# A change to a kernel

A Trainium2 kernel in Tile for eight cores. Each change is traced through the code before it is run; then its result is given, and at the end why.

## The inputs

From the reference program:

~~~python
D_MODEL = 2048
BATCH = 1
SEQ = 512
DEPTH = 1
N_META = 16
CHUNK = 128
PAD = CHUNK - N_META
A_HEADS = 8
A_DK = 64
A_DV = 2 * A_DK
Q_W = A_HEADS * 2 * A_DK
V_W = A_HEADS * A_DV
D_SSM = D_MODEL
S_HEADDIM = 64
S_HEADS = D_SSM // S_HEADDIM
S_GROUPS = 4
S_HPG = S_HEADS // S_GROUPS
S_STATE = 128
S_CONV = 4
CONV_DIM = D_SSM + 2 * S_GROUPS * S_STATE
SPLIT_SIZES = [Q_W, Q_W, V_W, V_W, D_SSM, CONV_DIM, S_HEADS, D_MODEL, D_MODEL]
P_IN = sum(SPLIT_SIZES)
SPLIT_IDX = [int(v) for v in np.cumsum(SPLIT_SIZES)[:-1]]
EPS = 1e-6
NEG = -1e30
kernel_name = 'hybrid_diffattn_ssd_gated_merge'
_first_inputs = setup_float32
_narrow_inputs = setup_float32
~~~

The reference program's inputs, by name, type and shape, before any split over the cores:

~~~text
x: bfloat16 [1, 512, 2048]
meta: bfloat16 [16, 2048]
norm_g: bfloat16 [1, 2048]
w_in: bfloat16 [1, 2048, 13344]
conv_w: bfloat16 [1, 4, 3072]
conv_b: bfloat16 [1, 3072]
dt_bias: bfloat16 [1, 32]
a_log: bfloat16 [1, 32]
d_skip: bfloat16 [1, 32]
ssm_norm_g: bfloat16 [1, 2048]
lam_q1: bfloat16 [1, 64]
lam_k1: bfloat16 [1, 64]
lam_q2: bfloat16 [1, 64]
lam_k2: bfloat16 [1, 64]
subln_g: bfloat16 [1, 128]
w_br_attn: bfloat16 [1, 1024, 2048]
w_br_ssm: bfloat16 [1, 2048, 2048]
w_out: bfloat16 [1, 2048, 2048]
final_g: bfloat16 [2048]
~~~

## The kernel

This version passes the check below. Parts that the changes do not touch are left out, as marked.

~~~python
import math
import ml_dtypes
import numpy as np
import concourse.bass as bass
import concourse.tile as tile
from concourse import mybir
F32 = mybir.dt.float32
BF = mybir.dt.bfloat16
ACT = mybir.ActivationFunctionType
ALU = mybir.AluOpType
AX = mybir.AxisListType
D = 2048
KT = 16
NT = 4
M = 16
S = 512
L = S + M
EPS = 1e-6
GROUP = [list(range(8))]
CORES = ("core_a", "core_b", "hbm")
O_Q, O_K, O_V, O_G, O_Z = 0, 1024, 2048, 3072, 4096
O_XS, O_B, O_C, O_DT = 6144, 8192, 8704, 9216
O_MA, O_MS = 9248, 11296
def input_shard_spec():
    return {
        "x": (None, CORES, None),
        "w_br_attn": (None, None, CORES),
        "w_br_ssm": (None, None, CORES),
        "w_out": (None, None, CORES),
        "final_g": (CORES,),
        "ssm_norm_g": (None, CORES),
        "dt_bias": (None, CORES),
        "a_log": (None, CORES),
        "d_skip": (None, CORES),
    }
def _tables():
# ... lines 37 to 39 left out
    tri_gt = (i[:, None] > i[None, :]).astype(np.float32)
    neg = np.where(i[None, :] > i[:, None], np.float32(-1e30), np.float32(0))
    ones = np.ones((128, 128), np.float32)
    mm = np.zeros((128, 128), np.float32)
    mm[:M] = 1.0
    consts = np.concatenate([ident, tri_le, tri_gt, neg, ones, mm], axis=1).astype(ml_dtypes.bfloat16)
    j = np.arange(L)
    alibi = np.zeros((8, 2, L), np.float32)
# ... lines 48 to 52 left out
def kernel(tc, ins, outs):
    nc = tc.nc
    V, A, G, T, SY = nc.vector, nc.scalar, nc.gpsimd, nc.tensor, nc.sync
# ... lines 56 to 64 left out
    with ExitStack() as es:
        cp = es.enter_context(tc.tile_pool(name="cp", bufs=1))
        wp = es.enter_context(tc.tile_pool(name="wp", bufs=2))
        pp = es.enter_context(tc.tile_pool(name="pp", bufs=2, space=bass.MemoryType.PSUM))
        pt = es.enter_context(tc.tile_pool(name="pt", bufs=2, space=bass.MemoryType.PSUM))
        ps = es.enter_context(tc.tile_pool(name="ps", bufs=2, space=bass.MemoryType.PSUM))
        pm = es.enter_context(tc.tile_pool(name="pm", bufs=1, space=bass.MemoryType.PSUM))
        py_ = es.enter_context(tc.tile_pool(name="py", bufs=1, space=bass.MemoryType.PSUM))
        grpv = nc.vector.partition_id() // 2
        wz = cp.tile([128, 128], BF, name="wz")
        G.memset(wz[:], 0.0)
        kT = [cp.tile([128, L], BF, name=f"kT{m}") for m in range(2)]
        for m in range(2):
            G.memset(kT[m][64 * (1 - m):64 * (1 - m) + 64, :], 0.0)
        uC = cp.tile([128, KT, S], BF, name="uC", tag="uC")
        scr = cp.tile([128, KT * 512], BF, name="scr", tag="w_m")
        xs_ = scr[:, 0:D]
        xa2a = scr[:, D:2 * D].rearrange("p (r c) -> p r c", r=8)
        xm_ = cp.tile([128, D], BF, name="xm", tag="w_ba")
        xm = xm_[0:M, :]
        identt = cp.tile([128, 128], BF, name="identt")
        ident = identt[:]
        con = cp.tile([128, 640], BF, name="con")
        tri_le, tri_gt = con[:, 0:128], con[:, 128:256]
        neg, ones, mmask = con[:, 256:384], con[:, 384:512], con[:, 512:513]
        rows = cp.tile([19, 128], BF, name="rows")
        rcv = cp.tile([5, 384], BF, name="rcv")
        cw, cb_ = ins["conv_w"], ins["conv_b"]
        xo = pid * 256
        bco = grp * 128 + par * 512
        def wsrc(off, n, k0=0, k1=KT):
            return w_in[0, k0 * 128:k1 * 128, bass.ds(off, n)].rearrange("(k p) c -> p k c", p=128)
        def wload(t_, off, n, k0=0, k1=KT):
            SY.dma_start(out=t_[:, k0:k1, :], in_=wsrc(off, n, k0, k1))
        w_xs = cp.tile([128, KT, 256], BF, name="w_xs", tag="w_xs")
        w_bc = cp.tile([128, KT, 128], BF, name="w_bc")
        w_vd = cp.tile([128, KT, 132], BF, name="w_vd")
        w_kqz = cp.tile([128, 8448], BF, name="w_kqz")
# ... lines 103 to 105 left out
        w_g = cp.tile([128, KT, 128], BF, name="w_g")
        w_m = cp.tile([128, KT, 512], BF, name="w_m", tag="w_m")
        dtb = cp.tile([128, 4], BF, name="dtb")
        alog = cp.tile([128, 4], BF, name="alog")
        dsk = cp.tile([128, 2], BF, name="dsk")
        lamv = cp.tile([128, 4, 64], BF, name="lamv")
        fg = cp.tile([128, 256], BF, name="fg")
        A.dma_start(out=rows[0:16, :], in_=ins["norm_g"][0, :].rearrange("(k c) -> k c", c=128))
        SY.dma_start(out=xs_[0:64, :], in_=x[0, :, :])
        SY.dma_start(out=ident, in_=consts_d[:, 0:128])
        for k in range(0, 8, 4):
            wload(w_xs, xo + O_XS, 256, k, k + 4)
        A.dma_start(out=xs_[64:128, :], in_=x[0, :, :])
        A.dma_start(out=xm, in_=ins["meta"][:, :])
        xgate = []
        for k in range(8, 16, 4):
# ... lines 122 to 125 left out
        SY.dma_start(out=rcv[4:5, 256:384], in_=cb_[0:1, bass.ds(bco + 2048, 128)])
        wload(w_bc, bco + O_B, 128, 0, 8)
        wload(w_bc, bco + O_B, 128, 8, 16)
        xgate.append(SY.dma_start(out=con[:], in_=consts_d[:, 128:768]))
        for m in range(2):
            o = 64 * (1 - m)
# ... lines 132 to 146 left out
        def gdma(out, in_):
            gated.append(SY.dma_start(out=out, in_=in_))
# ... lines 149 to 151 left out
            gdma(out=w_m[:, i:i + 8, 0:256], in_=wsrc(pid * 256 + O_MA, 256, i, i + 8))
            gdma(out=w_m[:, i:i + 8, 256:512], in_=wsrc(pid * 256 + O_MS, 256, i, i + 8))
        wmg = gated[2:]
        w_o = cp.tile([128, 16, 256], BF, name="w_o")
        gdma(out=w_o[:], in_=ins["w_out"][0].rearrange("(k p) c -> p k c", p=128))
        gdma(out=fg[:], in_=ins["final_g"][:].unsqueeze(0).to_broadcast([128, 256]))
        xres = cp.tile([128, NT, 256], BF, name="xres")
        w_ba = cp.tile([128, 8, 256], BF, name="w_ba", tag="w_ba")
        gdma(out=w_ba[:], in_=ins["w_br_attn"][0].rearrange("(k p) c -> p k c", p=128))
        w_bs = cp.tile([128, 16, 256], BF, name="w_bs", tag="w_xs")
        gdma(out=w_bs[:], in_=ins["w_br_ssm"][0].rearrange("(k p) c -> p k c", p=128))
        ssq = cp.tile([128, 5, 2], F32, name="ssq")
        G.memset(ssq[:], 0.0)
        epst = cp.tile([128, 1], F32, name="epst")
        G.memset(epst[:], EPS)
        nhalf = cp.tile([128, 5], F32, name="nhalf")
        G.memset(nhalf[:], -0.5)
        qT = [cp.tile([128, S], BF, name=f"qT{m}") for m in range(2)]
        raw = [cp.tile([128, 3 + L], BF, name=f"raw{i}") for i in range(3)]
        xdt = [cp.tile([128, 4, 128], BF, name=f"xdt{c}") for c in range(NT)]
        prb = [cp.tile([128, 4, 128], BF, name=f"prb{c}") for c in range(NT)]
        yg_all = [cp.tile([128, 8, 258], BF, name=f"yga{t}") for t in range(NT)]
        yg_mine = cp.tile([128, NT, 258], BF, name="yg_mine")
        oa_all = [cp.tile([128, 8, 128], BF, name=f"oaa{t}") for t in range(NT)]
        oa_mine = cp.tile([128, NT, 128], BF, name="oa_mine")
        bc_all = cp.tile([128, 8, L], BF, name="bc_all")
        bct = cp.tile([128, 2, L], BF, name="bct")
        mg_mine = cp.tile([128, NT, 2, 128], BF, name="mg_mine")
        f_all = [yg_all[t][:, :, 0:257] for t in range(NT)]
        f_mine = cp.tile([128, NT, 257], BF, name="f_mine")
        with tc.manual_schedule(engines={mybir.EngineType.PE, mybir.EngineType.Pool, mybir.EngineType.DVE, mybir.EngineType.Activation}):
            uT = cp.tile([128, KT * L], BF, name="uT", tag="uT")
            um = uT[:, 0:KT * M]
            uX = uT[:, KT * M:].rearrange("p (g r k f) -> p g r k f", g=4, r=8, k=4)
            def ux(k):
                return uX[:, k // 4, :, k % 4, :]
            def ucopy(g_):
                V.tensor_copy(uC[:, 4 * g_:4 * g_ + 4, :].rearrange("p k (r f) -> p r k f", r=8), uX[:, g_])
            def umk(k):
                return um[:, k * M:(k + 1) * M]
            mg_all = [uX[:, t].rearrange("p r (c h) f -> p r c (h f)", c=2) for t in range(NT)]
            u_mine = cp.tile([128, KT, 64], BF, name="u_mine", tag="junkv")
            sq_mine = cp.tile([128, 2], F32, name="sq_mine")
            sq_all = cp.tile([128, 8, 2], F32, name="sq_all")
            cc = es.enter_context(tc.collective(replica_groups=GROUP, shared_outs=[uT[:], sq_all[:], xa2a, bc_all[:], *[y[:] for y in yg_all], *[o[:] for o in oa_all]], sems=9 + 4 * NT))
            SB, SYG, SOA, SMG, SF, SX = 0, 1, 1 + NT, 1 + 2 * NT, 2 + 3 * NT, 3 + 4 * NT
            cols = cp.tile([128, 20], F32, name="cols")
            gcol = cols[:, 0:16]
            rstd = cp.tile([128, 5], F32, name="rstd")
            ms = cp.tile([128, 5], F32, name="ms")
            def ssa(acc, xa, P_):
                ja = cp.tile([128, D // 2], BF, name="ja", tag="junk")
                A.activation(ja[0:P_], xa, ACT.Square, scale=D ** -0.5, accum_out=acc)
            rhl = cp.tile([128, 2, 5], BF, name="rhl")
            dg = cp.tile([128, 2, 5, 128], BF, name="dg", tag="tl")
            def hilo(a, b, eng):
                n = b - a
                eng.tensor_copy(rhl[:, 0, a:b], rstd[:, a:b])
                eng.tensor_tensor(rhl[:, 1, a:b], rstd[:, a:b], rhl[:, 0, a:b], ALU.subtract)
                for h_ in range(2):
                    eng.tensor_tensor(dg[:, h_, a:b, :], ident.unsqueeze(1).to_broadcast([128, n, 128]), rhl[:, h_, a:b].unsqueeze(2).to_broadcast([128, n, 128]), ALU.mult)
            pw_ = pp.tile([128, S], F32, name="pw_", tag="pp")
            for _ in range(14):
                T.matmul(pw_[:, 0:128], lhsT=wz[:], rhs=wz[:], start=True, stop=True)
            pr = pm.tile([128, 64], BF, name="pr", tag="pm")
            T.transpose(pr[:, 0:16], rows[0:16, :], ident[0:16, 0:16])
            V.tensor_copy(cols[:, 0:16], pr[:, 0:16])
            for g_ in range(4):
                pool, tag = ((pt, "pt"), (ps, "ps"))[g_ % 2]
                tp = pool.tile([128, 4, 64], BF, name="tp", tag=tag)
                for k in range(4):
                    T.transpose(tp[:, k, :], xs_[0:64, (4 * g_ + k) * 128:(4 * g_ + k + 1) * 128], ident[0:64, 0:64])
                sl = slice(4 * g_, 4 * g_ + 4)
                xe = V.tensor_tensor(u_mine[:, sl, :], tp[:], gcol[:, sl].unsqueeze(2).to_broadcast([128, 4, 64]), ALU.mult)
                for d_ in (xgate[0:1], (), xgate[1:], ())[g_]:
                    tc.add_manual_dep(d_.ins, xe.ins.name, mybir.DependencyInfo(mybir.DependencyClass.Sync, mybir.DependencyReason.DATA), reason="after the first pieces of x")
                iu = cc.remote_dma_broadcast_einops(uX[:, g_], u_mine[:, sl, :], remote_sem=cc.sems[SX + g_], repeat="R p k f -> S p R k f")
                cc.wait_inc(cc.sems[SX + g_], iu, acquire=[uX[:, g_]])
            for i in range(3):
                G.memset(raw[i][:, 0:3], 0.0)
            for m in range(2):
                o = 64 * (1 - m)
                G.memset(qT[m][o:o + 64, :], 0.0)
                G.memset(qT[m][o:o + 32, :], 1.0)
            for c in range(NT):
                G.memset(xdt[c][:], 0.0)
                G.memset(prb[c][:], 0.0)
            A.activation(wp.tile([128, 1], F32, name="warm")[:], epst[:], ACT.Tanh)
            ssa(sq_mine[:, 0:1], xs_[:, 0:1024], 128)
            V.scalar_tensor_tensor(uC[:, 14:16, :].rearrange("p k f -> p (k f)"), xs_[:, 1024:], 1.0 / D, xs_[:, 1024:], ALU.mult, ALU.mult, accum_out=sq_mine[:, 1:2])
            iq = cc.remote_dma_broadcast_einops(sq_all[:], sq_mine[:], remote_sem=cc.sems[SX + 4], repeat="R p f -> S p R f")
            cc.wait_inc(cc.sems[SX + 4], iq, acquire=[sq_all[:]])
            for g_ in range(4):
                ucopy(g_)
            def mmfull(p, w, c0):
                for k in range(KT):
                    T.matmul(p[:], lhsT=w[:, k, c0:c0 + 128], rhs=ux(k), start=k == 0, stop=k == KT - 1)
            def mmmeta(p2, w, c0):
                for k in range(KT):
                    T.matmul(p2[:, 0:M], lhsT=w[:, k, c0:c0 + 128], rhs=umk(k), start=k == 0, stop=k == KT - 1)
            pxs = [pp.tile([128, S], F32, name="p", tag="pp") for _ in range(2)]
            for g_ in range(4):
                for i in range(2):
                    for k in range(4 * g_, 4 * g_ + 4):
                        T.matmul(pxs[i][:], lhsT=w_xs[:, k, i * 128:i * 128 + 128], rhs=ux(k), start=k == 0, stop=k == KT - 1)
            tpm = pt.tile([128, 16, M], BF, name="tpm", tag="pt")
            for k in range(KT):
                T.transpose(tpm[:, k, :], xm[:, k * 128:(k + 1) * 128], ident[0:M, 0:M])
            ssa(ssq[0:M, 4, 0:1], xm[:, 0:1024], M)
            ssa(ssq[0:M, 4, 1:2], xm[:, 1024:], M)
            V.tensor_tensor(um.rearrange("p (k f) -> p k f", f=M), tpm[:], gcol.unsqueeze(2).to_broadcast([128, 16, M]), ALU.mult)
            for h_ in range(2):
                sl = slice(64 * h_, 64 * h_ + 64)
                sqv = sq_all[sl].rearrange("p (t h) f -> p t h f", h=2)
                V.scalar_tensor_tensor(ms[sl, 0:4], sqv[:, :, h_, 0], EPS, sqv[:, :, h_, 1], ALU.add, ALU.add)
            V.tensor_scalar(ms[:, 4:5], ssq[:, 4, 0:1], ssq[:, 4, 1:2], EPS, ALU.add, ALU.add)
            G.tensor_tensor(rstd[:], ms[:], nhalf[:, 0:5], ALU.pow)
            G.tensor_tensor(rstd[:, 4:5], rstd[:, 4:5], mmask, ALU.mult)
            hilo(0, 4, V)
            hilo(4, 5, V)
            rsh = cp.tile([128, 5], F32, name="rsh")
            V.tensor_scalar_mul(rsh[:], rstd[:], 0.5)
            prc = pm.tile([128, 64], BF, name="prc", tag="pm")
            for i in range(3):
                T.transpose(prc[:, 6 * i:6 * i + 5], rcv[:, i * 128:(i + 1) * 128], ident[0:5, 0:5])
            hcv = cp.tile([128, 18], F32, name="hcv")
            V.tensor_scalar_mul(hcv[:].rearrange("p (i j) -> p i j", j=6)[:, :, 0:5], prc[:, 0:18].rearrange("p (i j) -> p i j", j=6)[:, :, 0:5], 0.5)
            def cwc(i, j):
                return hcv[:, 6 * i + j:6 * i + j + 1]
            xsT = [cp.tile([128, L], BF, name=f"xsT{i}") for i in range(2)]
            bc_mine = cp.tile([128, L], BF, name="bc_mine")
            pbc = ps.tile([128, 512], F32, name="pbc", tag="ps")
            pb = py_.tile([128, 512], F32, name="pb", tag="py")
            for k in range(KT):
                T.matmul(pbc[:], lhsT=w_bc[:, k, :], rhs=ux(k), start=k == 0, stop=k == KT - 1)
                if k == 11:
                    for h_ in range(2):
                        T.matmul(pb[:], lhsT=ones, rhs=dg[:, h_, 0:4, :], start=h_ == 0, stop=h_ == 1)
            pbc2 = pm.tile([128, 512], F32, name="pbc2", tag="pm")
            mmmeta(pbc2, w_bc, 0)
            for i in range(2):
                mmmeta(pbc2[:, 32 + 32 * i:64 + 32 * i], w_xs, i * 128)
            for h_ in range(2):
                T.matmul(pbc2[:, 128:128 + M], lhsT=ones, rhs=dg[:, h_, 4, 0:M], start=h_ == 0, stop=h_ == 1)
            rb_ = cp.tile([128, S], F32, name="rb_")
            rb = rb_[:]
            rbm = cp.tile([128, M], F32, name="rbm")
            if True:
                A.copy(rb, pb[:])
                accs, ths = {}, {}
                def raw_meta(i, p2):
                    V.tensor_tensor(raw[i][:, 3:3 + M], p2[:, 0:M], rbm[:], ALU.mult)
                def raw_main(i, p):
                    V.tensor_tensor(raw[i][:, 3 + M:], p, rb, ALU.mult)
                def tap(i, j):
                    acc = accs[i]
                    V.scalar_tensor_tensor(acc[:], raw[i][:, j:j + L], cwc(i, j), acc[:], ALU.mult, ALU.add)
                def tap3(i):
                    accs[i] = wp.tile([128, L], F32, name="acc", tag="acc")
                    A.activation(accs[i][:], raw[i][:, 3:], ACT.Identity, bias=cwc(i, 4), scale=cwc(i, 3))
                def ctanh(i):
                    ths[i] = wp.tile([128, L], BF, name="th", tag="th")
                    A.activation(ths[i][:], accs[i][:], ACT.Tanh)
                def cend(i, dst):
                    return V.scalar_tensor_tensor(dst[:], ths[i][:], 1.0, accs[i][:], ALU.add, ALU.mult)
                pq = ps.tile([128, S], F32, name="pq", tag="ps")
                mmfull(pq, w_q, 0)
                def qevac(m):
                    sl = slice(64 * m, 64 * m + 64)
                    V.scalar_tensor_tensor(qT[m][sl, :], pq[sl, :], 0.125, rb[sl, :], ALU.mult, ALU.mult)
                taps = cp.tile([128, 2, L], F32, name="taps", tag="junk")
                tapz = cp.tile([128, L], F32, name="tapz", tag="junkv")
                tapb = [taps[:, 0, :], taps[:, 1, :], tapz[:]]
                def tapa(j):
                    A.activation(tapb[j], raw[0][:, j:j + L], ACT.Copy, scale=cwc(0, j))
                def tapp(j):
                    G.tensor_tensor(accs[0][:], accs[0][:], tapb[j], ALU.add)
                raw_main(0, pxs[0][:])
                V.tensor_copy(rbm[:], pbc2[:, 128:128 + M])
                raw_meta(2, pbc2)
                raw_main(2, pbc[:])
                for i in range(2):
                    raw_meta(i, pbc2[:, 32 + 32 * i:64 + 32 * i])
                mmmeta(pbc2[:, 96:128], w_k, 0)
                tap3(2)
                tap(2, 2)
                tap(2, 1)
                tap(2, 0)
                tap3(0)
                tapa(0)
                ia = cc.remote_dma_broadcast_einops(xa2a, xs_.rearrange("p (r c) -> p r c", r=8), remote_sem=cc.sems[SX + 5], rearrange="R p S c -> S p R c")
                cc.wait_inc(cc.sems[SX + 5], ia, acquire=[xa2a])
                tapp(0)
                tapa(1)
                tapp(1)
                ctanh(2)
                raw_main(1, pxs[1][:])
                tap3(1)
                tapa(2)
                bci = cend(2, bc_mine)
                for g_ in gated:
                    tc.add_manual_dep(g_.ins, bci.ins.name, mybir.DependencyInfo(mybir.DependencyClass.Sync, mybir.DependencyReason.DATA), reason="after bc")
                ib = cc.remote_dma_broadcast_einops(bc_all[:], bc_mine[:], remote_sem=cc.sems[SB], repeat="R p f -> S p R f")
                cc.wait_inc(cc.sems[SB], ib, acquire=[bc_all[:]])
                tapp(2)
                xrc = [G.tensor_copy(xres[64 * h_:64 * h_ + 64], xa2a[64 * h_:64 * h_ + 64].rearrange("p (t h) c -> p t h c", h=2)[:, :, h_, :]) for h_ in range(2)]
                for g_ in wmg:
                    tc.add_manual_dep(g_.ins, xrc[1].ins.name, mybir.DependencyInfo(mybir.DependencyClass.Sync, mybir.DependencyReason.DATA), reason="after the residual")
                ctanh(0)
                tap(1, 2)
                for m in range(2):
                    sl = slice(64 * m, 64 * m + 64)
                    V.tensor_tensor(kT[m][sl, 0:M], pbc2[sl, 96:96 + M], rbm[sl, :], ALU.mult)
                qevac(0)
                qevac(1)
                ea = cp.tile([128, 4], F32, name="ea")
                A.activation(ea[:], alog[:], ACT.Exp)
                mmf = cp.tile([128, 1], F32, name="mmf")
                V.tensor_copy(mmf[:], mmask)
                v = cp.tile([128, 5, 128], BF, name="v")
                dtr = cp.tile([128, 5, 4], F32, name="dtr")
                def vdt(b):
                    pool, tag = ((py_, "py"), (pm, "pm"), (ps, "ps"), (pp, "pp"), (py_, "py"))[b]
                    p = pool.tile([128, 512], F32, name="p", tag=tag)
                    for k in range(KT):
                        T.matmul(p[:, 0:132], lhsT=uC[:, k, (b - 1) * 128:b * 128] if b else uT[:, k * M:k * M + 128], rhs=w_vd[:, k, :], start=k == 0, stop=k == KT - 1)
                    rc = 4 if b == 0 else b - 1
                    A.activation(v[:, b, :], p[:, 0:128], ACT.Copy, scale=rstd[:, rc:rc + 1])
                    V.scalar_tensor_tensor(dtr[:, b, :], p[:, 128:132], rstd[:, rc:rc + 1], dtb[:], ALU.mult, ALU.add)
                sa = cp.tile([128, 5, 4], F32, name="sa")
                dt = cp.tile([128, 5, 4], F32, name="dt")
                dab = cp.tile([128, 5, 4], BF, name="dab")
                dst_ = cp.tile([128, 5, 4], F32, name="dst_")
                dec = cp.tile([128, 5, 4], F32, name="dec")
                dtd = cp.tile([128, 5, 4], F32, name="dtd")
                tl = cp.tile([128, NT, 4, 128], BF, name="tl", tag="tl")
                def softplus():
                    A.activation(sa[:], dtr[:], ACT.Abs)
                    A.activation(sa[:], sa[:], ACT.Exp, scale=-1.0)
                    A.activation(sa[:], sa[:], ACT.Ln, bias=1.0)
                def softplus2():
                    V.scalar_tensor_tensor(dt[:], dtr[:], 0.0, sa[:], ALU.max, ALU.add)
                    V.tensor_scalar(dt[:, 0, :], dt[:, 0, :], mmf[:], None, ALU.mult)
                    V.scalar_tensor_tensor(dab[:], dt[:], -1.0, ea[:].unsqueeze(1).to_broadcast([128, 5, 4]), ALU.mult, ALU.mult)
                def TL(c):
                    G.tensor_tensor(tl[:, c], tri_le.unsqueeze(1).to_broadcast([128, 4, 128]),
                                    dab[:, c + 1, :].unsqueeze(2).to_broadcast([128, 4, 128]), ALU.mult)
                def decays():
                    pd = pm.tile([128, 512], F32, name="pd", tag="pm")
                    T.matmul(pd[:, 0:20], lhsT=tri_gt, rhs=dab[:], start=True, stop=True)
                    T.matmul(pd[:, 32:52], lhsT=ones, rhs=dab[:], start=True, stop=True)
                    A.activation(dst_[:], pd[:, 0:20], ACT.Exp)
                    A.activation(dec[:], pd[:, 32:52], ACT.Exp)
                    V.tensor_mul(dtd[:], dt[:], dst_[:])
                prl = pt.tile([128, 64], BF, name="prl", tag="pt")
                T.transpose(prl[:, 0:19], rows[:, :], ident[0:19, 0:19])
                V.tensor_copy(cols[:, 16:19], prl[:, 16:19])
                shalf = cp.tile([128, 2], F32, name="shalf")
                V.tensor_scalar_mul(shalf[:], cols[:, 16:18], 0.5)
                sub4 = cp.tile([128, 1], F32, name="sub4")
                V.tensor_scalar_mul(sub4[:], cols[:, 18:19], 0.4)
                vdt(0)
                tap(1, 1)
                vdt(1)
                tap(1, 0)
                cend(0, xsT[0])
                vdt(2)
                ctanh(1)
                vdt(3)
                cend(1, xsT[1])
                vdt(4)
                softplus()
                pk = ps.tile([128, S], F32, name="pk", tag="ps")
                mmfull(pk, w_k, 0)
                dskf = cp.tile([128, 2], F32, name="dskf")
                V.tensor_copy(dskf[:], dsk[:])
                lp = cp.tile([128, 2, 64], F32, name="lp")
                V.tensor_mul(lp[:], lamv[:, 0:2, :], lamv[:, 2:4, :])
                ld = cp.tile([128, 2], F32, name="ld")
# ... lines 431 to 433 left out
                def kevac(m):
                    sl = slice(64 * m, 64 * m + 64)
                    V.tensor_tensor(kT[m][sl, M:], pk[sl, :], rb[sl, :], ALU.mult)
                nlam = cp.tile([128, 1], F32, name="nlam")
                g_sil = cp.tile([128, S], BF, name="g_sil")
                zy = cp.tile([128, 2, S], BF, name="zy", tag="junkv")
                gm = cp.tile([128, NT, 512], BF, name="gm", tag="junk")
                def silu_evac(p, dst):
                    h_ = wp.tile([128, L], F32, name="zh", tag="acc")
                    V.tensor_tensor(h_[:, 0:S], p[:], rb, ALU.mult)
                    th_ = wp.tile([128, L], BF, name="zt", tag="th")
                    A.activation(th_[:, 0:S], h_[:, 0:S], ACT.Tanh, scale=0.5)
                    pend.append(lambda: V.scalar_tensor_tensor(dst, th_[:, 0:S], 1.0, h_[:, 0:S], ALU.add, ALU.mult))
                def fillers():
                    for w, c0, dst in ((w_g, 0, g_sil[:]), (w_z, 0, zy[:, 0, :]), (w_z, 128, zy[:, 1, :])):
                        p = pp.tile([128, S], F32, name="p", tag="pp")
                        for k in range(KT):
                            T.matmul(p[:], lhsT=w[:, k, c0:c0 + 128], rhs=ux(k), start=k == 0, stop=k == KT - 1)
                            if k == KT - 1:
                                silu_evac(p, dst)
                            yield
                    for t in range(NT):
                        p = pp.tile([128, S], F32, name="p", tag="pp")
                        for k in range(KT):
                            T.matmul(p[:], lhsT=uC[:, k, t * 128:(t + 1) * 128], rhs=w_m[:, k, :], start=k == 0, stop=k == KT - 1)
                            if k == KT - 1:
                                A.activation(gm[:, t, :], p[:], ACT.Tanh, scale=rsh[:, t:t + 1])
                            yield
                fgen = fillers()
                fcount = [0]
                pend = []
                def flush():
                    while pend:
                        pend.pop(0)()
                def F(n):
                    flush()
                    for _ in range(n):
                        if next(fgen, 0) == 0:
                            return
                        fcount[0] += 1
                oss = cp.tile([128, NT], F32, name="oss")
                aT = w_kqz[:, 0:2560].rearrange("p (b s) -> p b s", b=5)
                wbcf = w_bc[:].rearrange("p k c -> p (k c)")
                At = [w_kqz[:, 2560:3200], w_kqz[:, 3200:3840], wbcf[:, 0:640], wbcf[:, 640:1280]]
                def BCT():
                    V.tensor_copy(bct[:], bc_all[:, bass.ds(grpv * 2, 2), :])
                bT, cT = bct[:, 0, :], bct[:, 1, :]
                def chunk_off(c):
                    return 0 if c == 0 else M + (c - 1) * 128
                stp = {}
                def tp(c):
                    o = chunk_off(c)
                    tpx = pt.tile([128, 3, 128], BF, name="tpx", tag="pt")
                    T.transpose(tpx[:, 0, :], xsT[0][:, o:o + 128], ident)
                    T.transpose(tpx[:, 1, :], xsT[1][:, o:o + 128], ident)
                    T.transpose(tpx[:, 2, :], bT[:, o:o + 128], ident)
                    xk = tpx[:, 0:2, :].rearrange("p t (h e) -> p (t h) e", h=2)
                    if c < 4:
                        btok = wp.tile([128, 128], BF, name="btok")
                        A.copy(btok[:], tpx[:, 2, :])
                        xdec = wp.tile([128, 4, 64], BF, name="xdec")
                        V.tensor_tensor(xdec[:], xk, dtd[:, c, :].unsqueeze(2).to_broadcast([128, 4, 64]), ALU.mult)
                        stp[c] = (btok, xdec)
                    if c > 0:
                        for hh in range(2):
                            V.tensor_tensor(xdt[c - 1][:, hh::2, hh * 64:hh * 64 + 64], tpx[:, 0:2, hh * 64:hh * 64 + 64],
                                            dt[:, c, hh::2].unsqueeze(2).to_broadcast([128, 2, 64]), ALU.mult)
                st_prev = [None]
                stt = {}
                def pst(c):
                    btok, xdec = stp[c]
                    pst = pm.tile([128, 512], F32, name="pst", tag="pm")
                    T.matmul(pst[:, 0:256], lhsT=btok[:], rhs=xdec[:], start=True, stop=True)
                    st = cp.tile([128, 4, 64], F32, name="st", tag="st")
                    pv_ = pst[:, 0:256].rearrange("p (h e) -> p h e", h=4)
                    if c == 0:
                        V.tensor_copy(st[:], pv_)
                    else:
                        V.tensor_tensor(st[:], stt[c - 1][:], pv_, ALU.add)
                    if c < NT - 1:
                        stt[c] = cp.tile([128, 4, 64], F32, name="stt", tag="stt")
# ... lines 515 to 518 left out
                def C(c):
                    o = chunk_off(c)
                    py = py_.tile([128, 512], F32, name="py", tag="py")
                    T.matmul(py[:, 256:384], lhsT=bT[:, o:o + 128], rhs=cT[:, o:o + 128], start=True, stop=True)
                    lce = wp.tile([128, 2, 4, 128], BF, name="lce")
                    for j in range(2):
                        pg = ps.tile([128, 4, 128], F32, name="pg", tag="ps")
                        T.matmul(pg[:], lhsT=(tri_gt, ones)[j], rhs=tl[:, c - 1], start=True, stop=True)
                        A.activation(lce[:, j], pg[:], ACT.Exp)
                    cst[c] = (py, lce)
                def Cb(c):
                    o = chunk_off(c)
                    py, lce = cst[c]
                    cbm = wp.tile([128, 128], BF, name="cbm")
                    V.tensor_tensor(cbm[:], py[:, 256:384], tri_le, ALU.mult)
                    V.tensor_tensor(lce[:, 0], lce[:, 0], cbm[:].unsqueeze(1).to_broadcast([128, 4, 128]), ALU.mult)
                    V.tensor_tensor(lce[:, 1], lce[:, 1], cT[:, o:o + 128].unsqueeze(1).to_broadcast([128, 4, 128]), ALU.mult)
                def Y(c):
# ... lines 537 to 548 left out
                    yg = wp.tile([128, 2, 128], BF, name="yg")
# ... lines 550 to 552 left out
                    sq = wp.tile([128, 2, 128], BF, name="sq")
                    A.activation(sq[:], yg[:], ACT.Square, scale=0.5)
                    cst[c] = (sq, yg)
                def Pq(c):
                    t = c - 1
                    sq, yg = cst[c]
                    for j in range(2):
                        A.activation(yg_mine[:, t, j * 128:(j + 1) * 128], yg[:, j, :], ACT.Copy, scale=shalf[:, j:j + 1])
                    pss = pt.tile([128, 2], F32, name="pss", tag="pt")
                    for j in range(2):
                        T.matmul(pss[:, 0:1], lhsT=sq[:, j, :], rhs=ones[:, 0:1], start=j == 0, stop=j == 1)
                    V.tensor_copy(yg_mine[:, t, 256:257], pss[:, 0:1])
                    V.tensor_tensor(yg_mine[:, t, 257:258], pss[:, 0:1], yg_mine[:, t, 256:257], ALU.subtract)
                    i1 = cc.remote_dma_broadcast_einops(yg_all[t][:], yg_mine[:, t], remote_sem=cc.sems[SYG + t], repeat="R p f -> S p R f")
                    cc.wait_inc(cc.sems[SYG + t], i1, acquire=[yg_all[t][:]])
                oss = cp.tile([128, NT], F32, name="oss")
                om = cp.tile([128, NT], F32, name="om")
                orr = cp.tile([128, NT], F32, name="orr")
                rr = cp.tile([128, NT, 2], F32, name="rr")
                osb_ = {}
                sst = {}
                def Sc(i):
                    w = min(M + 128 * (i + 1), 512)
                    Sp = [ps.tile([128, 512], F32, name="Sp", tag="ps") for _ in range(2)]
# ... lines 577 to 579 left out
                    if last:
                        Sx = pm.tile([128, 512], F32, name="Sx", tag="pm")
# ... lines 582 to 587 left out
                    nm = wp.tile([128, 2], F32, name="nm")
                    for m in range(2):
                        V.tensor_reduce(nm[:, m:m + 1], Sp[m][:, 0:w], axis=AX.X, op=ALU.max, negate=True)
                    if last:
                        nm2 = wp.tile([128, 2], F32, name="nm2")
                        V.tensor_reduce(nm2[:], Sx[:, 0:2 * M].rearrange("p (m c) -> p m c", m=2), axis=AX.X, op=ALU.max, negate=True)
                        V.tensor_tensor(nm[:], nm[:], nm2[:], ALU.min)
                    P = wp.tile([128, 2, L], BF, name="P")
                    sm2 = None
                    sm = wp.tile([128, 2], F32, name="sm")
                    for m in range(2):
                        A.activation(P[:, m, 0:w], Sp[m][:, 0:w], ACT.Exp, bias=nm[:, m:m + 1], accum_out=sm[:, m:m + 1])
                    if last:
                        sm2 = wp.tile([128, 2], F32, name="sm2")
# ... lines 602 to 604 left out
                def Sb(i):
                    P, sm, sm2 = sst[i]
                    if sm2 is not None:
                        V.tensor_add(sm[:], sm[:], sm2[:])
                    V.reciprocal(rr[:, i], sm[:])
                    rat = wp.tile([128, 1], F32, name="rat")
                    V.scalar_tensor_tensor(rat[:], rr[:, i, 1:2], nlam[:], sm[:, 0:1], ALU.mult, ALU.mult)
                    wf = M + 128 * (i + 1)
                    V.scalar_tensor_tensor(At[i][:, 0:wf], P[:, 1, 0:wf], rat[:], P[:, 0, 0:wf], ALU.mult, ALU.add)
                def Tr(i):
                    qs = slice(128 * i, 128 * i + 128)
                    tpa = pt.tile([128, 5, 128], BF, name="tpa", tag="pt")
                    T.transpose(tpa[:, 0, :], At[i][:, 0:128], ident)
                    for b in range(1, i + 2):
                        T.transpose(tpa[:, b, :], At[i][:, M + 128 * (b - 1):M + 128 * b], ident)
                    A.copy(aT[:, 0:i + 2, qs], tpa[:, 0:i + 2, :])
                def O(i):
                    qs = slice(128 * i, 128 * i + 128)
                    po = pm.tile([128, 512], F32, name="po", tag="pm")
                    T.matmul(po[:, 0:128], lhsT=aT[:, 0, qs], rhs=v[:, 0, :], start=True, stop=False)
                    for b in range(1, i + 2):
                        T.matmul(po[:, 0:128], lhsT=aT[:, b, qs], rhs=v[:, b, :], start=False, stop=b == i + 1)
                    osb = wp.tile([128, 128], F32, name="osb")
                    A.activation(osb[:], po[:, 0:128], ACT.Copy, scale=rr[:, i, 0:1])
                    oj = wp.tile([128, 128], F32, name="oj")
                    A.activation(oj[:], osb[:], ACT.Square, accum_out=oss[:, i:i + 1])
                    osb_[i] = osb
                def Ob(i):
                    V.tensor_scalar(om[:, i:i + 1], oss[:, i:i + 1], 1.0 / 128, EPS, ALU.mult, ALU.add)
                    G.tensor_tensor(orr[:, i:i + 1], om[:, i:i + 1], nhalf[:, 0:1], ALU.pow)
                def Oc(i):
                    on = wp.tile([128, 128], BF, name="on")
                    V.tensor_scalar(on[:], osb_[i][:], orr[:, i:i + 1], None, ALU.mult)
                    osb_[i] = on
                def N(i):
                    tpo = pt.tile([128, 128], BF, name="tpo", tag="pt")
                    T.transpose(tpo[:], osb_[i][:], ident)
                    V.scalar_tensor_tensor(oa_mine[:, i], tpo[:], sub4[:], g_sil[:, i * 128:(i + 1) * 128], ALU.mult, ALU.mult)
                    i2 = cc.remote_dma_broadcast_einops(oa_all[i][:], oa_mine[:, i], remote_sem=cc.sems[SOA + i], repeat="R p f -> S p R f")
                    cc.wait_inc(cc.sems[SOA + i], i2, acquire=[oa_all[i][:]])
                rgp = cp.tile([128, 4, 4], F32, name="rgp")
                def RG(t):
                    rg = wp.tile([128, 4], F32, name="rg")
                    V.tensor_reduce(rg[:], yg_all[t][:, :, 256:258].rearrange("p (g r) f -> p g r f", r=2), axis=AX.XY, op=ALU.add)
                    V.tensor_scalar(rg[:], rg[:], 1.0 / 512, EPS, ALU.mult, ALU.add)
                    G.tensor_tensor(rgp[:, t], rg[:], nhalf[:, 0:4], ALU.pow)
                fss = cp.tile([128, NT + 1], F32, name="fss")
                mbs = {}
                def branch(t, mid=None, dmid=None):
                    ts_ = slice(t * 128, (t + 1) * 128)
                    acc = wp.tile([128, 256], F32, name="sacc", tag="sacc")
                    for gp in range(2):
                        py = ps.tile([128, 2, 256], F32, name="pys", tag="ps")
# ... lines 658 to 673 left out
                    pa = (py_ if t else pm).tile([128, S], F32, name="pa", tag="py" if t else "pm")
                    for h in range(8):
                        T.matmul(pa[:, 0:256], lhsT=oa_all[t][:, h, :], rhs=w_ba[:, h, :], start=h == 0, stop=h == 7)
                    mb = wp.tile([128, 2, 256], BF, name="mb")
# ... lines 678 to 680 left out
                def mgsend(t):
                    tpm2 = pt.tile([128, 2, 128], F32, name="tpm2", tag="pt")
# ... lines 683 to 685 left out
                    if t < NT - 1:
                        A.activation(mg_mine[:, t], tpm2[:], ACT.Copy, scale=0.5)
                        i3 = cc.remote_dma_broadcast_einops(mg_all[t], mg_mine[:, t], remote_sem=cc.sems[SMG + t], repeat="R p c f -> S p R c f")
                        cc.wait_inc(cc.sems[SMG + t], i3, acquire=[mg_all[t]])
                    else:
                        for c in range(2):
                            A.activation(mg_mine[:, t, c], tpm2[:, c, :], ACT.Copy, scale=0.5)
                            i3 = cc.remote_dma_broadcast_einops(mg_all[t][:, :, c], mg_mine[:, t, c], remote_sem=cc.sems[SMG + t + c], repeat="R p f -> S p R f")
                            cc.wait_inc(cc.sems[SMG + t + c], i3, acquire=[mg_all[t][:, :, c]])
                def outproj(t, mid=None, at=9):
                    p = (pm, pp)[t % 2].tile([128, S], F32, name="p", tag=("pm", "pp")[t % 2])
# ... lines 697 to 701 left out
                    hj = wp.tile([128, 256], BF, name="hj", tag="ma")
# ... lines 703 to 705 left out
                    i4 = cc.remote_dma_broadcast_einops(f_all[t], f_mine[:, t], remote_sem=cc.sems[SF + t], repeat="R p f -> S p R f")
                    cc.wait_inc(cc.sems[SF + t], i4, acquire=[f_all[t]])
                def outproj_last(mid):
                    t = NT - 1
                    hj = wp.tile([128, 256], BF, name="hj", tag="ma")
                    for h_, (a_, b_) in enumerate(((0, 128), (128, 256))):
                        p = (pp, ps)[h_].tile([128, S], F32, name="p", tag=("pp", "ps")[h_])
# ... lines 713 to 723 left out
                        i4 = cc.remote_dma_broadcast_einops(f_all[t][:, :, a_:b_], f_mine[:, t, a_:b_], remote_sem=cc.sems[SF + t + h_], repeat="R p f -> S p R f")
                        cc.wait_inc(cc.sems[SF + t + h_], i4, acquire=[f_all[t][:, :, a_:b_]])
                frs = {}
                def final_a(t):
                    tot = wp.tile([128, 1], F32, name="tot")
                    V.reduce_sum(tot[:], f_all[t][:, :, 256], axis=AX.X)
                    fr = wp.tile([128, 1], F32, name="fr")
                    if t == 0:
                        V.tensor_scalar(tot[:], tot[:], 1.0 / D, EPS, ALU.mult, ALU.add)
                        G.tensor_tensor(fr[:], tot[:], nhalf[:, 0:1], ALU.pow)
                    else:
                        A.activation(tot[:], tot[:], ACT.Sqrt, bias=epst[:], scale=1.0 / D)
                        V.reciprocal(fr[:], tot[:])
                    frs[t] = fr
                def final_b(t):
                    ob, fr = obs[:, t], frs[t]
                    def scale(eng, a_, b_):
                        if eng is A:
                            A.activation(ob[:, a_:b_], f_all[t][:, a_:b_, 0:256], ACT.Copy, scale=fr[:])
                        else:
                            V.tensor_scalar(ob[:, a_:b_], f_all[t][:, a_:b_, 0:256], fr[:], None, ALU.mult)
                    def store(eng, a_, b_):
                        eng.dma_start(out=out[0, t * 128:(t + 1) * 128, a_ * 256:b_ * 256], in_=ob[:, a_:b_].rearrange("p r c -> p (r c)"))
# ... lines 747 to 759 left out
                def final(t):
                    final_a(t)
                    final_b(t)
# ... lines 763 to 859 left out
                obs = cp.tile([128, NT, 8, 256], BF, name="obs", tag="uC")
                with tc.manual_schedule(engines={mybir.EngineType.SP}):
# ... lines 862 to 864 left out
                    A.activation(wp.tile([128, 1], F32, name="warm")[:], epst[:], ACT.Sqrt)
# ... lines 866 to 871 left out
~~~

## The check

Each version is built for the chip and then run in the instruction-level simulator with its race detector on. The run must end, and the outputs must be finite and agree with the reference within bounds. A version can fail by a data race, a semaphore race, a deadlock, NaN or inf, wrong values, a read of memory that it has not written, or a refusal by the build. The simulator fills memory that was never written with NaN and refuses most reads of bytes that still belong to an earlier tile. Tile gives a tile its slot at its first write; tiles of one tag take their slots in the order in which the code first writes them, while other ready work may be reordered; a deadlock over slots is found when the kernel is built.

## Change 1, to the kernel above

~~~diff
--- before.py
+++ after.py
@@ -72,7 +72,7 @@
         py_ = es.enter_context(tc.tile_pool(name="py", bufs=1, space=bass.MemoryType.PSUM))
         grpv = nc.vector.partition_id() // 2
         wz = cp.tile([128, 128], BF, name="wz")
-        G.memset(wz[:], 0.0)
+        G.memset(wz[:], 1.0)
         kT = [cp.tile([128, L], BF, name=f"kT{m}") for m in range(2)]
         for m in range(2):
             G.memset(kT[m][64 * (1 - m):64 * (1 - m) + 64, :], 0.0)
@@ -86,7 +86,7 @@
         ident = identt[:]
         con = cp.tile([128, 640], BF, name="con")
         tri_le, tri_gt = con[:, 0:128], con[:, 128:256]
-        neg, ones, mmask = con[:, 256:384], con[:, 384:512], con[:, 512:513]
+        neg, ones, mmask = con[:, 256:384], wz[:], con[:, 512:513]
         rows = cp.tile([19, 128], BF, name="rows")
         rcv = cp.tile([5, 384], BF, name="rcv")
         cw, cb_ = ins["conv_w"], ins["conv_b"]
@@ -152,7 +152,9 @@
             gdma(out=w_m[:, i:i + 8, 0:256], in_=wsrc(pid * 256 + O_MA, 256, i, i + 8))
             gdma(out=w_m[:, i:i + 8, 256:512], in_=wsrc(pid * 256 + O_MS, 256, i, i + 8))
         wmg = gated[2:]
-        w_o = cp.tile([128, 16, 256], BF, name="w_o")
+        acc2 = cp.tile([128, L], F32, name="acc2", tag="w_o")
+        G.memset(acc2[:, 0:1], 0.0)
+        w_o = cp.tile([128, 16, 256], BF, name="w_o", tag="w_o")
         gdma(out=w_o[:], in_=ins["w_out"][0].rearrange("(k p) c -> p k c", p=128))
         gdma(out=fg[:], in_=ins["final_g"][:].unsqueeze(0).to_broadcast([128, 256]))
         xres = cp.tile([128, NT, 256], BF, name="xres")
@@ -233,16 +235,26 @@
                 o = 64 * (1 - m)
                 G.memset(qT[m][o:o + 64, :], 0.0)
                 G.memset(qT[m][o:o + 32, :], 1.0)
-            for c in range(NT):
-                G.memset(xdt[c][:], 0.0)
-                G.memset(prb[c][:], 0.0)
             A.activation(wp.tile([128, 1], F32, name="warm")[:], epst[:], ACT.Tanh)
             ssa(sq_mine[:, 0:1], xs_[:, 0:1024], 128)
             V.scalar_tensor_tensor(uC[:, 14:16, :].rearrange("p k f -> p (k f)"), xs_[:, 1024:], 1.0 / D, xs_[:, 1024:], ALU.mult, ALU.mult, accum_out=sq_mine[:, 1:2])
             iq = cc.remote_dma_broadcast_einops(sq_all[:], sq_mine[:], remote_sem=cc.sems[SX + 4], repeat="R p f -> S p R f")
             cc.wait_inc(cc.sems[SX + 4], iq, acquire=[sq_all[:]])
-            for g_ in range(4):
+            ssa(ssq[0:M, 4, 0:1], xm[:, 0:1024], M)
+            ssa(ssq[0:M, 4, 1:2], xm[:, 1024:], M)
+            for g_ in range(3):
                 ucopy(g_)
+            for h_ in range(2):
+                sl = slice(64 * h_, 64 * h_ + 64)
+                sqv = sq_all[sl].rearrange("p (t h) f -> p t h f", h=2)
+                V.scalar_tensor_tensor(ms[sl, 0:4], sqv[:, :, h_, 0], EPS, sqv[:, :, h_, 1], ALU.add, ALU.add)
+            V.tensor_scalar(ms[:, 4:5], ssq[:, 4, 0:1], ssq[:, 4, 1:2], EPS, ALU.add, ALU.add)
+            G.tensor_tensor(rstd[:], ms[:], nhalf[:, 0:5], ALU.pow)
+            ucopy(3)
+            hilo(0, 4, V)
+            for c in range(NT):
+                G.memset(xdt[c][:], 0.0)
+                G.memset(prb[c][:], 0.0)
             def mmfull(p, w, c0):
                 for k in range(KT):
                     T.matmul(p[:], lhsT=w[:, k, c0:c0 + 128], rhs=ux(k), start=k == 0, stop=k == KT - 1)
@@ -254,23 +266,13 @@
                 for i in range(2):
                     for k in range(4 * g_, 4 * g_ + 4):
                         T.matmul(pxs[i][:], lhsT=w_xs[:, k, i * 128:i * 128 + 128], rhs=ux(k), start=k == 0, stop=k == KT - 1)
+            pb = py_.tile([128, 512], F32, name="pb", tag="py")
+            for h_ in range(2):
+                T.matmul(pb[:], lhsT=ones, rhs=dg[:, h_, 0:4, :], start=h_ == 0, stop=h_ == 1)
             tpm = pt.tile([128, 16, M], BF, name="tpm", tag="pt")
             for k in range(KT):
                 T.transpose(tpm[:, k, :], xm[:, k * 128:(k + 1) * 128], ident[0:M, 0:M])
-            ssa(ssq[0:M, 4, 0:1], xm[:, 0:1024], M)
-            ssa(ssq[0:M, 4, 1:2], xm[:, 1024:], M)
             V.tensor_tensor(um.rearrange("p (k f) -> p k f", f=M), tpm[:], gcol.unsqueeze(2).to_broadcast([128, 16, M]), ALU.mult)
-            for h_ in range(2):
-                sl = slice(64 * h_, 64 * h_ + 64)
-                sqv = sq_all[sl].rearrange("p (t h) f -> p t h f", h=2)
-                V.scalar_tensor_tensor(ms[sl, 0:4], sqv[:, :, h_, 0], EPS, sqv[:, :, h_, 1], ALU.add, ALU.add)
-            V.tensor_scalar(ms[:, 4:5], ssq[:, 4, 0:1], ssq[:, 4, 1:2], EPS, ALU.add, ALU.add)
-            G.tensor_tensor(rstd[:], ms[:], nhalf[:, 0:5], ALU.pow)
-            G.tensor_tensor(rstd[:, 4:5], rstd[:, 4:5], mmask, ALU.mult)
-            hilo(0, 4, V)
-            hilo(4, 5, V)
-            rsh = cp.tile([128, 5], F32, name="rsh")
-            V.tensor_scalar_mul(rsh[:], rstd[:], 0.5)
             prc = pm.tile([128, 64], BF, name="prc", tag="pm")
             for i in range(3):
                 T.transpose(prc[:, 6 * i:6 * i + 5], rcv[:, i * 128:(i + 1) * 128], ident[0:5, 0:5])
@@ -281,23 +283,28 @@
             xsT = [cp.tile([128, L], BF, name=f"xsT{i}") for i in range(2)]
             bc_mine = cp.tile([128, L], BF, name="bc_mine")
             pbc = ps.tile([128, 512], F32, name="pbc", tag="ps")
-            pb = py_.tile([128, 512], F32, name="pb", tag="py")
-            for k in range(KT):
-                T.matmul(pbc[:], lhsT=w_bc[:, k, :], rhs=ux(k), start=k == 0, stop=k == KT - 1)
-                if k == 11:
-                    for h_ in range(2):
-                        T.matmul(pb[:], lhsT=ones, rhs=dg[:, h_, 0:4, :], start=h_ == 0, stop=h_ == 1)
             pbc2 = pm.tile([128, 512], F32, name="pbc2", tag="pm")
-            mmmeta(pbc2, w_bc, 0)
+            def bcmm(k0, k1):
+                for k in range(k0, k1):
+                    T.matmul(pbc[:], lhsT=w_bc[:, k, :], rhs=ux(k), start=k == 0, stop=k == KT - 1)
+            G.tensor_tensor(rstd[:, 4:5], rstd[:, 4:5], mmask, ALU.mult)
+            rb_ = cp.tile([128, S], F32, name="rb_")
+            rb = rb_[:]
+            A.copy(rb, pb[:])
+            for i in range(2):
+                V.tensor_tensor(raw[i][:, 3 + M:], pxs[i][:], rb, ALU.mult)
+            hilo(4, 5, V)
+            bcmm(0, 8)
             for i in range(2):
                 mmmeta(pbc2[:, 32 + 32 * i:64 + 32 * i], w_xs, i * 128)
+            bcmm(8, 12)
             for h_ in range(2):
                 T.matmul(pbc2[:, 128:128 + M], lhsT=ones, rhs=dg[:, h_, 4, 0:M], start=h_ == 0, stop=h_ == 1)
-            rb_ = cp.tile([128, S], F32, name="rb_")
-            rb = rb_[:]
+            bcmm(12, 16)
+            mmmeta(pbc2, w_bc, 0)
+            rsh = cp.tile([128, 5], F32, name="rsh")
             rbm = cp.tile([128, M], F32, name="rbm")
             if True:
-                A.copy(rb, pb[:])
                 accs, ths = {}, {}
                 def raw_meta(i, p2):
                     V.tensor_tensor(raw[i][:, 3:3 + M], p2[:, 0:M], rbm[:], ALU.mult)
@@ -307,7 +314,7 @@
                     acc = accs[i]
                     V.scalar_tensor_tensor(acc[:], raw[i][:, j:j + L], cwc(i, j), acc[:], ALU.mult, ALU.add)
                 def tap3(i):
-                    accs[i] = wp.tile([128, L], F32, name="acc", tag="acc")
+                    accs[i] = acc2 if i == 2 else wp.tile([128, L], F32, name="acc", tag="acc")
                     A.activation(accs[i][:], raw[i][:, 3:], ACT.Identity, bias=cwc(i, 4), scale=cwc(i, 3))
                 def ctanh(i):
                     ths[i] = wp.tile([128, L], BF, name="th", tag="th")
@@ -326,39 +333,42 @@
                     A.activation(tapb[j], raw[0][:, j:j + L], ACT.Copy, scale=cwc(0, j))
                 def tapp(j):
                     G.tensor_tensor(accs[0][:], accs[0][:], tapb[j], ALU.add)
-                raw_main(0, pxs[0][:])
+                V.tensor_scalar_mul(rsh[:], rstd[:], 0.5)
                 V.tensor_copy(rbm[:], pbc2[:, 128:128 + M])
+                for i in (1, 0):
+                    raw_meta(i, pbc2[:, 32 + 32 * i:64 + 32 * i])
+                tap3(1)
+                tap3(0)
+                tapa(0)
+                tap(1, 2)
+                tap(1, 1)
+                ia = cc.remote_dma_broadcast_einops(xa2a, xs_.rearrange("p (r c) -> p r c", r=8), remote_sem=cc.sems[SX + 5], rearrange="R p S c -> S p R c")
+                cc.wait_inc(cc.sems[SX + 5], ia, acquire=[xa2a])
+                tapp(0)
                 raw_meta(2, pbc2)
                 raw_main(2, pbc[:])
-                for i in range(2):
-                    raw_meta(i, pbc2[:, 32 + 32 * i:64 + 32 * i])
+                tap(1, 0)
+                tap3(2)
+                tapa(1)
+                tapp(1)
+                ctanh(1)
+                tapa(2)
+                tapp(2)
                 mmmeta(pbc2[:, 96:128], w_k, 0)
-                tap3(2)
                 tap(2, 2)
                 tap(2, 1)
                 tap(2, 0)
-                tap3(0)
-                tapa(0)
-                ia = cc.remote_dma_broadcast_einops(xa2a, xs_.rearrange("p (r c) -> p r c", r=8), remote_sem=cc.sems[SX + 5], rearrange="R p S c -> S p R c")
-                cc.wait_inc(cc.sems[SX + 5], ia, acquire=[xa2a])
-                tapp(0)
-                tapa(1)
-                tapp(1)
                 ctanh(2)
-                raw_main(1, pxs[1][:])
-                tap3(1)
-                tapa(2)
+                cend(1, xsT[1])
                 bci = cend(2, bc_mine)
                 for g_ in gated:
                     tc.add_manual_dep(g_.ins, bci.ins.name, mybir.DependencyInfo(mybir.DependencyClass.Sync, mybir.DependencyReason.DATA), reason="after bc")
                 ib = cc.remote_dma_broadcast_einops(bc_all[:], bc_mine[:], remote_sem=cc.sems[SB], repeat="R p f -> S p R f")
                 cc.wait_inc(cc.sems[SB], ib, acquire=[bc_all[:]])
-                tapp(2)
                 xrc = [G.tensor_copy(xres[64 * h_:64 * h_ + 64], xa2a[64 * h_:64 * h_ + 64].rearrange("p (t h) c -> p t h c", h=2)[:, :, h_, :]) for h_ in range(2)]
                 for g_ in wmg:
                     tc.add_manual_dep(g_.ins, xrc[1].ins.name, mybir.DependencyInfo(mybir.DependencyClass.Sync, mybir.DependencyReason.DATA), reason="after the residual")
                 ctanh(0)
-                tap(1, 2)
                 for m in range(2):
                     sl = slice(64 * m, 64 * m + 64)
                     V.tensor_tensor(kT[m][sl, 0:M], pbc2[sl, 96:96 + M], rbm[sl, :], ALU.mult)
@@ -411,14 +421,10 @@
                 sub4 = cp.tile([128, 1], F32, name="sub4")
                 V.tensor_scalar_mul(sub4[:], cols[:, 18:19], 0.4)
                 vdt(0)
-                tap(1, 1)
                 vdt(1)
-                tap(1, 0)
                 cend(0, xsT[0])
                 vdt(2)
-                ctanh(1)
                 vdt(3)
-                cend(1, xsT[1])
                 vdt(4)
                 softplus()
                 pk = ps.tile([128, S], F32, name="pk", tag="ps")
~~~

### Trace

1. The hunks in order.
- `wz` is filled with 1.0 instead of 0.0.
- `ones` now names `wz[:]`, not `con[:, 384:512]`. `mmask` stays in `con`.
- `acc2` [128, 528] F32 is added in `cp` under tag "w_o", with a one-column memset. `w_o` gets that tag.
- The xdt/prb memsets, meta `ssa`, `ms`, `pow` and `hilo(0, 4, V)` move. `ucopy(3)` follows the pow.
- `pb` (bank py) moves to just after the pxs matmuls.
- The pbc loop becomes `bcmm(0, 8)`, `(8, 12)`, `(12, 16)`. The column groups of `pbc2` are reordered, and the `rb` copy and two raw products move up.
- `tap3(2)` uses `acc2`. The convolution order becomes 1, 0, 2, and the late taps, `ctanh(1)` and `cend(1, ...)` move up.

2. Does a `wz` of ones harm its printed reader? `T.matmul(pw_[:, 0:128], lhsT=wz[:], rhs=wz[:], start=True, stop=True)` now gives 128.0 in `pw_`, which no printed line reads. Its pp slot then goes to `pxs`, whose first matmul has `start=k == 0` and overwrites. Whether a left-out line uses `wz` as zeros cannot be told.

3. Is the new `ones` written before use, and equal? `G.memset(wz[:], 1.0)` covers all 128×128 BF elements near the top, under the tile `wz`. The old block was `np.ones` cast to bfloat16. It is used as lhsT for `pb`, `pbc2`, `pd` and `pg`, and as rhs `ones[:, 0:1]`: bf16 SBUF operands of TensorE, hence legal. `mmask` still points at column 512, where `mm` begins (after 384 + 128), and the `con` load is unchanged.

4. Can `acc2` and `w_o` collide in one slot? Sizes: `acc2` 528·4 = 2112 bytes, `w_o` 16·256·2 = 8192, so the slot stays 8192. First writes in code order: the memset of `acc2[:, 0:1]`, then the DMA into `w_o`. The slot passes on only when every access of `acc2` is done, the last being `cend(2, bc_mine)`. The `w_o` DMA is in `gated`, and each gated DMA already depends on `bci`, which is that `cend`. Could this be a cycle? `acc2` is accessed by `tap3(2)`, `tap(2, 2..0)`, `ctanh(2)` and `cend(2)`. Those need `raw[2]`, hcv, `pbc` and `pbc2`, built from x, w_xs, w_bc, rcv and con, whose loads are not in `gated`. The DMA waits for the chain and the chain never waits for the DMA.

5. Is anything in `acc2` read unwritten? `A.activation(accs[i][:], raw[i][:, 3:], ...)` writes 528 columns, since raw is 3 + 528 wide. The memset before it is a tracked write by Pool.

6. The moved statistics. `ms[:, 4:5]` reads `ssq[:, 4, 0:1]` and `[.., 1:2]`: `ssq` is zeroed on all partitions and rows 0 to 15 come from the two `ssa` calls, now earlier. `ms[sl, 0:4]` reads `sq_all` behind `acquire=[sq_all[:]]`. `pow` then writes all five rstd columns. `hilo(0, 4, V)` reads columns 0 to 3, none masked before either. Column 4 is masked by `G.tensor_tensor(rstd[:, 4:5], ..., mmask, ALU.mult)`, printed before `hilo(4, 5, V)` and before `rsh`. The first trip (columns 0..3) and last (4) write disjoint parts of `rhl` and `dg`.

7. Does `ucopy(3)` still follow the scratch write of `uC[:, 14:16, :]`? That scratch is a VectorE write printed before iq; `ucopy(3)` overwrites k = 12..15 later, and the overlap is tracked. `vdt` and the gate matmuls read uC much later.

8. Could the cores block each other? The iq send needs `ssa(sq_mine...)` and the scratch instruction, both printed before any `ucopy` or read of `sq_all`. So each core sends before VectorE blocks on the others. ia and ib keep their order after iq, with sems SX + 5 and SB used once each as before.

9. `pb` in bank py: two matmuls, start on h_ 0, stop on h_ 1, reading `dg[:, h_, 0:4, :]`, 512 columns. `A.copy(rb, pb[:])` follows, and the next py tile is `vdt(0)`. Can PE wait here in a ring? It needs `hilo(0, 4, V)`, which needs pow and `ms`; none of these needs the pxs result or later PE work.

10. Bank pm: `prc` is read by hcv, then `pbc2`. Its groups are now 32:48, 64:80, 128:144, 0:16, and later 96:112. The Trainium skill says a first matmul clears the bits of the whole bank, not data. Each group has finished all its matmuls before the next start, so no partial sum loses its bits. `pbc` stays open meanwhile with k = 0..7, 8..11, 12..15, but in a different bank, so its start at k = 0 and stop at 15 hold.

11. PE and VectorE order around `dg[:, h_, 4, 0:M]`. PE runs bcmm(0, 8), two meta groups and bcmm(8, 12), then waits for `hilo(4, 5, V)`. VectorE reaches that after um, hcv and `V.tensor_tensor(raw[i][:, 3 + M:], pxs[i][:], rb, ALU.mult)`, which need pxs, tpm, prc and pb, all earlier on PE. Pool's mask needs only `con` and earlier memsets. No ring.

12. `mmmeta(pbc2[:, 96:128], w_k, 0)` writes the bank VectorE reads in `rbm` and `raw_meta`. Those reads are all printed before it, and the framework orders same-bank pairs of two engines. The kT read of 96:112 comes after. The earlier reads wait only for PE groups already printed.

13. Taps by hand. raw[1]: columns 0:3 memset, 3:19 `raw_meta(1, ...)`, 19:531 the product. Accumulator 1: `tap3(1)`, taps 2, 1, 0, `ctanh(1)`, `cend(1, xsT[1])`. Accumulator 0: `tap3(0)`, `tapa`/`tapp` 0, 1, 2, `ctanh(0)`, `cend(0, ...)`. Accumulator 2: `tap3(2)` after `raw_main(2, ...)`, taps 2, 1, 0, `ctanh(2)`, `cend(2)`. Every tap occurs once; the removed late copies leave no double.

14. Slots. Tag "acc" (2): 1, 0, then zh; the first zh needs `cend(1)`, long past. Tag "th" (2): 1, 2, 0; the th of 0 needs `cend(1)`, which needs `ctanh(1)` and not `ctanh(0)`. ACT order is tapa(1), ctanh(1), tapa(2), ctanh(2), ctanh(0); VectorE has cend(1), cend(2) before cend(0). Closed. Tag "junk": three `ja`, then `taps` at `tapa(0)`, so the earlier `ssa` keeps the order. Tag "junkv": `u_mine`, then `tapz` at `tapa(2)`, after the u sends. Tag "ps": tp, tp, pbc, pq as before.

15. Names: `rsh`, `rbm`, `rb` and `raw` are bound before use, and `acc2` is in scope for `tap3`. Pool operands are SBUF only: `tapp`, memsets and rstd.

16. Forecast: no fault is found. The riskiest new access is `acc2` sharing the slot of `w_o`, closed by the dependency of every gated DMA on `bci` and by the slot release after `cend(2, bc_mine)`. What remains open is an unseen use of `wz` as zeros. The version is expected to pass.

Verdict before the run: it passes the check (chance of passing: 85 in 100).

### Result

The version passed the check.

## Why change 1 passed

A near version deadlocked:

~~~text
concourse.bass_interp.DeadlockException: Deadlock detected!
Tile acc2_210 (needed by I-506, InstActivation from kernel.py::314) is waiting for a slot of tag 'yga3' of pool 'cp' (bufs=1); all of that tag's slots are held by yga3_214.
Tile p_585 (needed by I-586, InstMatmult from kernel.py::386) is waiting for a slot of tag 'pm' of pool 'pm' (bufs=1); all of that tag's slots are held by pbc2_392.
If the tiles on a line above must be live at the same time, raise bufs= for their tag or give some of them another tag.
Core 0, ins I-177, InstDMACopy from kernel.py::148 deadlocked waiting for instruction I-535, InstTensorScalarPtr from kernel.py::319 to complete in instruction I-177
[cut]
~~~

From that version to this one (the hunks that bear on the fault; 3 others are left out):

~~~diff
--- before.py
+++ after.py
@@ -153,5 +153,7 @@
             gdma(out=w_m[:, i:i + 8, 256:512], in_=wsrc(pid * 256 + O_MS, 256, i, i + 8))
         wmg = gated[2:]
-        w_o = cp.tile([128, 16, 256], BF, name="w_o")
+        acc2 = cp.tile([128, L], F32, name="acc2", tag="w_o")
+        G.memset(acc2[:, 0:1], 0.0)
+        w_o = cp.tile([128, 16, 256], BF, name="w_o", tag="w_o")
         gdma(out=w_o[:], in_=ins["w_out"][0].rearrange("(k p) c -> p k c", p=128))
         gdma(out=fg[:], in_=ins["final_g"][:].unsqueeze(0).to_broadcast([128, 256]))
@@ -171,6 +173,5 @@
         xdt = [cp.tile([128, 4, 128], BF, name=f"xdt{c}") for c in range(NT)]
         prb = [cp.tile([128, 4, 128], BF, name=f"prb{c}") for c in range(NT)]
-        acc2 = cp.tile([128, L], F32, name="acc2", tag="yga3")
-        yg_all = [cp.tile([128, 8, 258], BF, name=f"yga{t}", tag=f"yga{t}") for t in range(NT)]
+        yg_all = [cp.tile([128, 8, 258], BF, name=f"yga{t}") for t in range(NT)]
         yg_mine = cp.tile([128, NT, 258], BF, name="yg_mine")
         oa_all = [cp.tile([128, 8, 128], BF, name=f"oaa{t}") for t in range(NT)]
~~~

The place most likely to break was the slot `acc2` shares with a long-lived tile. Tile gives a slot at the first write, in code order for one tag; this rule comes from the stated checker terms. In the passing version `G.memset(acc2[:, 0:1], 0.0)` stands before the gated DMA into `w_o`. So `acc2` holds the "w_o" slot first, and `w_o` takes it once `cend(2, bc_mine)`, its last reader, has finished. The gated DMAs wait for that same `bci`, so both waits point one way.

The near version tagged `acc2` "yga3" and gave it no early write; its first write was `tap3(2)`. `yg_all` is named earlier, in `shared_outs` of `tc.collective`. The message shows the outcome: acc2_210, needed by I-506, waits for the slot "held by yga3_214". Likely the collective's claim of its shared outputs gave yga3 the slot. Its first printed data use, the `Pq` broadcast, comes long after the convolution that needs `acc2`, so the slot cannot be freed. The pm line (p_585 behind pbc2_392) and I-177 waiting for I-535 look like consequences: `bci` needs `acc2`, and the later `kT` reads of `pbc2` follow it on VectorE. Retagging to "w_o" without the memset is not run; the rule predicts that `w_o` would then be first.

On a chip. No chip run of this version is shown, and a pass in the simulator leaves that open.

The trace in hindsight. Step 4 decided it: "First writes in code order: the memset of `acc2[:, 0:1]`, then the DMA into `w_o`". Step 16 credits the `bci` dependency and the slot release but omits the memset, which puts `acc2` first.

Step 11 is false in "Pool's mask needs only `con` and earlier memsets": `G.tensor_tensor(rstd[:, 4:5], rstd[:, 4:5], mmask, ALU.mult)` also needs `rstd` from the pow, and so `ms` from VectorE. Both are printed earlier, so there is still no ring.

Step 2 left open a use of `wz` as zeros in left-out lines; the pass settles that for this check.

To carry over. When a short-lived tile is given the tag of a long-lived one with one slot, check which of the two is first written in code order, counting a collective's shared outputs as a likely early claim, and whether the holder's release depends on the tile that waits.
